# A change to a kernel

A Trainium2 kernel in Tile for eight cores. Each change is traced through the code before it is run; then its result is given, and at the end why.

## The inputs

From the reference program:

~~~python
D_MODEL = 1024
BATCH = 1
SEQ = 256
DEPTH = 2
GRID_W = 64
CTX_LEN = 256
N_MOD = 9
D_FF = int(math.ceil(8 * D_MODEL / 3 / 128)) * 128
FFN_RES = 0.5
ROPE_BASE = 10000.0
EPS = 1e-6
NEG_INF = -1e30
A_WIDTH = D_MODEL // 4
A_HEADS = 4
A_HEAD_DIM = A_WIDTH // A_HEADS
CHUNK = 128
B_WIDTH = D_MODEL // 2
B_HEADS = 4
B_V_DIM = B_WIDTH // B_HEADS
B_QK_DIM = B_V_DIM // 2
C_WIDTH = D_MODEL // 4
C_HEAD_DIM = 64
C_HEADS = C_WIDTH // C_HEAD_DIM
C_KV_HEADS = 2
C_GROUP = C_HEADS // C_KV_HEADS
WINDOW = 128
BLK = 128
D_MIX = A_WIDTH + B_WIDTH + C_WIDTH
W_UV_A = 2 * A_WIDTH
W_Q_B = B_HEADS * 2 * B_QK_DIM
W_Q_C = C_HEADS * C_HEAD_DIM
W_K_B = B_HEADS * 2 * B_QK_DIM
W_V_B = B_HEADS * B_V_DIM
W_K_C = C_KV_HEADS * C_HEAD_DIM
W_V_C = C_KV_HEADS * C_HEAD_DIM
IN_COLS = W_UV_A + W_Q_B + W_Q_C + W_K_B + W_V_B + W_K_C + W_V_C
KV_START = W_UV_A + W_Q_B + W_Q_C
KV_SPLITS = (W_K_B, W_K_B + W_V_B, W_K_B + W_V_B + W_K_C)
kernel_name = 'hybrid_diffusion_trunk'
def setup_float32(seed: int = 0) -> dict:
    key = jax.random.key(0)
    ks = jax.random.split(key, 19)
    f32 = jnp.float32
    nrm = lambda k, shape, s: jax.random.normal(k, shape, f32) * s
    return {
        'x': nrm(ks[0], (BATCH, SEQ, D_MODEL), 1.0),
        'c': nrm(ks[1], (BATCH, D_MODEL), 1.0),
        'ctx': nrm(ks[2], (BATCH, CTX_LEN, D_MODEL), 1.0),
        'c_ctx': nrm(ks[3], (D_MODEL,), 1.0),
        'w_mod': nrm(ks[4], (DEPTH, D_MODEL, N_MOD * D_MODEL), 0.5 * D_MODEL ** -0.5),
        'b_mod': nrm(ks[5], (DEPTH, N_MOD * D_MODEL), 0.01),
        'norm_pre': 1.0 + nrm(ks[6], (DEPTH, 3, D_MODEL), 0.02),
        'norm_post': 1.0 + nrm(ks[7], (DEPTH, 3, D_MODEL), 0.02),
        'ffn_w_gate': nrm(ks[8], (DEPTH, 2, D_MODEL, D_FF), D_MODEL ** -0.5),
        'ffn_w_up': nrm(ks[9], (DEPTH, 2, D_MODEL, D_FF), D_MODEL ** -0.5),
        'ffn_w_down': nrm(ks[10], (DEPTH, 2, D_FF, D_MODEL), D_FF ** -0.5),
        'w_in': nrm(ks[11], (DEPTH, D_MODEL, IN_COLS), D_MODEL ** -0.5),
        'w_out': nrm(ks[12], (DEPTH, D_MIX, D_MODEL), D_MIX ** -0.5),
        'gmlp_v_gain': 1.0 + nrm(ks[13], (DEPTH, A_HEADS, A_HEAD_DIM), 0.02),
        'gmlp_w_s': nrm(ks[14], (DEPTH, A_HEADS, CHUNK, CHUNK), CHUNK ** -0.5),
        'gmlp_b_s': nrm(ks[15], (DEPTH, A_HEADS, CHUNK), 0.02),
        'diff_lambda': nrm(ks[16], (DEPTH, 4, B_QK_DIM), 0.1),
        'diff_subln': 1.0 + nrm(ks[17], (DEPTH, B_V_DIM), 0.02),
        'swa_sink': nrm(ks[18], (DEPTH, C_HEADS), 0.5),
    }
def setup_float32(seed=0):
    import zlib
    import numpy as np
    out = dict(_drawn_inputs(seed))
    spreads = {}
    factors = {'norm_pre': 4.333,
     'norm_post': 5.449,
     'gmlp_v_gain': 8.0,
     'gmlp_b_s': 8.0,
     'diff_subln': 41.712,
     'swa_sink': 8.0}
    for name, (base, spread) in spreads.items():
        noise = np.random.default_rng([zlib.crc32(name.encode()), seed]).standard_normal(out[name].shape)
        drawn = base * np.exp(spread * noise) if base else spread * noise
        out[name] = __import__('jax').numpy.asarray(drawn.astype(out[name].dtype))
    for name, factor in factors.items():
        out[name] = (out[name] * factor).astype(out[name].dtype)
    return out
def setup_inputs():
    return {k: jnp.asarray(v).astype(jnp.bfloat16) for k, v in setup_float32(0).items()}
~~~

## The kernel

This version passes the check below.

~~~python
import math
import numpy as np
import concourse.bass as bass
from concourse import mybir
from concourse.masks import make_identity
from concourse.kernels.custom_comms.mesh import (
    tile_mesh_allgather_device,
    tile_mesh_alltoall_device,
    tile_mesh_reducescatter_device,
)
BF = mybir.dt.bfloat16
HF = mybir.dt.float16
F32 = mybir.dt.float32
ALU = mybir.AluOpType
ACTF = mybir.ActivationFunctionType
AX = mybir.AxisListType
GRP = [list(range(8))]
C8 = ("core_a", "core_b", "hbm")
AB = ("core_a", "core_b")
EPS = 1e-6
H, X = 0, 1
def input_shard_spec():
    return {
        "x": (None, C8, None),
        "ctx": (None, C8, None),
        "c": (None, C8),
        "c_ctx": (C8,),
        "w_mod": (None, C8, None),
        "ffn_w_gate": (None, None, None, C8),
        "ffn_w_up": (None, None, None, C8),
        "ffn_w_down": (None, None, C8, None),
        "gmlp_v_gain": (None, AB, None),
        "gmlp_w_s": (None, AB, None, None),
        "gmlp_b_s": (None, AB, None),
        "swa_sink": (None, AB),
    }
def _tables():
    pos = np.arange(256)
    inv = 10000.0 ** (-np.arange(16, dtype=np.float64) / 16)
    ar = (pos // 64)[None, :] * inv[:, None]
    ac = (pos % 64)[None, :] * inv[:, None]
    ang = np.concatenate([ar, ar, ac, ac], 0)
    cos = np.concatenate([np.cos(ang)] * 2, 0)
    sin = np.concatenate([np.sin(ang)] * 2, 0)
    sub = np.stack([(32 * np.arange(8)[:, None] + 16 * t + np.arange(16)[None, :]).ravel() for t in range(2)])
    bf = mybir.dt.np(BF)
    kcs = np.stack([cos, sin], 1).astype(np.float16)
    qcs = np.stack([np.stack([cos[:, s], sin[:, s]], 1) for s in sub]).astype(np.float16)
    mask = np.stack([np.where(np.abs(s[:, None] - pos[None, :]) <= 128, 0.0, -1e30) for s in sub]).astype(bf)
    R = np.zeros((128, 128), np.float32)
    for b in range(0, 128, 32):
        for i in range(16):
            R[b + i, b + 16 + i] = -1.0
            R[b + 16 + i, b + i] = 1.0
    return kcs, qcs, mask, np.ascontiguousarray(R.T).astype(bf)
def kernel(tc, ins, outs):
    nc = tc.nc
    ins = {k: v[tuple(slice(None) for _ in v.shape)] for k, v in ins.items()}
    kcs_np, qcs_np, mask_np, rot_np = _tables()
    d_kcs = nc.inline_tensor(kcs_np, name="t_kcs")
    d_qcs = nc.inline_tensor(qcs_np, name="t_qcs")
    d_mask = nc.inline_tensor(mask_np, name="t_mask")
    d_rot = nc.inline_tensor(rot_np, name="t_rot")
    d_id = nc.inline_tensor(np.eye(128, dtype=np.float32).astype(mybir.dt.np(BF)), name="t_id")
    import contextlib
    es = contextlib.ExitStack()
    with es:
        wp = es.enter_context(tc.sbuf_pool(name="w", bufs=1))
        sp = es.enter_context(tc.sbuf_pool(name="s", bufs=1))
        ps = es.enter_context(tc.psum_pool(name="ps", bufs=1))
        pid = nc.sync.partition_id()
        hd = pid // 2
        tt = pid % 2
        kv = pid // 4
        tv_ = nc.vector.partition_id() % 2
        def mmps(dt=F32):
            return ps.tile([128, 512 if dt == F32 else 1024], dt, name="mm", tag="mm", bufs=6)
        def stps():
            return ps.tile([128, 512], F32, name="st", tag="st", bufs=2)
        xin = wp.tile([64, 1024], BF, name="xin")
        nc.sync.dma_start(out=xin[0:32, :], in_=ins["ctx"][0])
        nc.sync.dma_start(out=xin[32:64, :], in_=ins["x"][0])
        cc = wp.tile([128, 2], BF, name="cc")
        nc.scalar.dma_start(out=cc[:, 0:1], in_=ins["c_ctx"].unsqueeze(1))
        nc.scalar.dma_start(out=cc[:, 1:2], in_=ins["c"].rearrange("a p -> p a"))
        ident = wp.tile([128, 128], BF, name="ident")
        nc.scalar.dma_start(out=ident[:], in_=d_id[:, :])
        wm = {}
        loads = []
        def ld(out, in_):
            i = nc.sync.dma_start(out=out, in_=in_)
            loads.append(i)
            return i
        def ld_mod(l, a, b):
            if l not in wm:
                wm[l] = wp.tile([128, 9216], BF, name=f"wm{l}", tag="wm")
            ld(wm[l][:, a:b], ins["w_mod"][l, :, a:b])
        ld_mod(0, 0, 3072)
        P1 = wp.tile([128, 128], BF, name="P1")
        P2 = wp.tile([128, 128], BF, name="P2")
        nc.gpsimd.memset(P1[:], 0.0)
        nc.gpsimd.memset(P2[:], 0.0)
        nc.scalar.dma_start(out=P1[0:72, :], in_=ins["b_mod"][0].rearrange("(t p) -> t p", p=128))
        nc.scalar.dma_start(out=P1[72:120, :], in_=ins["norm_pre"].rearrange("l s (k p) -> (l s k) p", p=128))
        nc.scalar.dma_start(out=P1[120:122, :], in_=ins["diff_subln"][:, :])
        nc.scalar.dma_start(out=P2[0:72, :], in_=ins["b_mod"][1].rearrange("(t p) -> t p", p=128))
        nc.scalar.dma_start(out=P2[72:120, :], in_=ins["norm_post"].rearrange("l s (k p) -> (l s k) p", p=128))
        nc.scalar.dma_start(out=P2[120:122, 0:64], in_=ins["gmlp_v_gain"].rearrange("l o c -> (l o) c"))
        wg, wu, wd = {}, {}, {}
        def ld_gu(l, j):
            for nm, d in (("ffn_w_gate", wg), ("ffn_w_up", wu)):
                t = wp.tile([128, 8, 352], BF, name=f"{nm}{l}{j}", tag=f"{nm}{(2 * l + j) % 3}")
                d[l, j] = t
                src = ins[nm][l, j].rearrange("(k p) f -> p k f", p=128)
                for a in (0, 4):
                    ld(t[:, a:a + 4, :], src[:, a:a + 4, :])
        def ld_d(l, j):
            t = wp.tile([128, 3, 1024], BF, name=f"wd{l}{j}", tag=f"wd{(2 * l + j) % 3}")
            wd[l, j] = t
            src = ins["ffn_w_down"][l, j]
            ld(t[:, 0:2, :], src[0:256, :].rearrange("(k p) m -> p k m", p=128))
            ld(t[0:96, 2, :], src[256:352, :])
        win = {}
        def ld_in(l):
            t = wp.tile([128, 8, 704], BF, name=f"win{l}", tag=f"win{l}")
            win[l] = t
            src = ins["w_in"][l].rearrange("(k p) f -> p k f", p=128)
            for o, n, s in (
                (128, 128, hd * 128 + 1280), (384, 128, hd * 128 + 1792), (640, 64, kv * 64 + 2304),
                (512, 64, kv * 64 + 2432), (0, 128, hd * 128 + 512), (320, 64, hd * 64 + 1024),
                (256, 64, hd * 64), (576, 64, hd * 64 + 256),
            ):
                ld(t[:, :, o:o + n], src[:, :, bass.ds(s, n)])
        wo = {}
        def ld_out(l):
            t = wp.tile([128, 4, 2, 1024], BF, name=f"wo{l}", tag=f"wo{l}")
            wo[l] = t
            src = ins["w_out"][l]
            ld(t[0:64, :, 0, :], src[0:256, :].rearrange("(h p) m -> p h m", p=64))
            ld(t[64:128, :, 0, :], src[768:1024, :].rearrange("(h p) m -> p h m", p=64))
            ld(t[:, :, 1, :], src[256:768, :].rearrange("(h p) m -> p h m", p=128))
        ld_gu(0, 0)
        ld_d(0, 0)
        ld_mod(0, 3072, 9216)
        kcs = wp.tile([128, 2, 256], HF, name="kcs")
        ld(kcs[:], d_kcs[:, :, :])
        qcs = wp.tile([128, 2, 128], HF, name="qcs")
        ld(qcs[:], d_qcs[bass.ds(tt, 1)].rearrange("o p a q -> (o p) a q"))
        maskt = wp.tile([128, 256], BF, name="maskt")
        ld(maskt[:], d_mask[bass.ds(tt, 1)].rearrange("o p q -> (o p) q"))
        rot = wp.tile([128, 128], BF, name="rot")
        ld(rot[:], d_rot[:, :])
        wsr = wp.tile([64, 2, 128], BF, name="wsr")
        bsb = wp.tile([64, 2, 64], BF, name="bsb")
        lamb = wp.tile([128, 2, 4, 64], BF, name="lamb")
        sinkb = wp.tile([128, 2], BF, name="sinkb")
        for l in range(2):
            wsrc = ins["gmlp_w_s"][l, 0].rearrange("(o t i) q -> t o i q", t=2, i=16)[bass.ds(tt, 1)]
            bsrc = ins["gmlp_b_s"][l, 0].rearrange("(o t i) -> t o i", t=2, i=16)[bass.ds(tt, 1)]
            for o in range(4):
                ld(wsr[16 * o:16 * o + 16, l, :], wsrc[:, o].rearrange("z i q -> (z i) q"))
                ld(bsb[:, l, 16 * o:16 * o + 16], bsrc[:, o].broadcast_to([64, 16]))
        ld(lamb[:], ins["diff_lambda"].rearrange("l f d -> (l f d)").unsqueeze(0).broadcast_to([128, 512]).rearrange("p (l f d) -> p l f d", l=2, f=4))
        ld(sinkb[:], ins["swa_sink"].rearrange("l o -> o l").broadcast_to([128, 2]))
        ld_in(0)
        ld_out(0)
        ld_gu(0, 1)
        ld_d(0, 1)
        ld_mod(1, 0, 4608)
        ld_mod(1, 4608, 9216)
        ld_gu(1, 0)
        ld_d(1, 0)
        ld_in(1)
        ld_out(1)
        ld_gu(1, 1)
        ld_d(1, 1)
        DEP = mybir.DependencyInfo(mybir.DependencyClass.Sync, mybir.DependencyReason.DATA)
        for i in range(4, len(loads)):
            tc.add_manual_dep(loads[i].ins, loads[i - 3].ins.name, DEP, reason="pace")
        ones = wp.tile([128, 128], BF, name="ones")
        nc.vector.memset(ones[:], 1.0 / 1024)
        identh = wp.tile([128, 128], HF, name="identh")
        nc.vector.tensor_copy(identh[:], ident[:])
        epst = wp.tile([128, 1], F32, name="epst")
        nc.vector.memset(epst[:], EPS)
        onesb = wp.tile([128, 128], BF, name="onesb")
        nc.vector.memset(onesb[:], 1.0 / 128)
        PT = []
        for P in (P1, P2):
            pt = mmps(BF)
            nc.tensor.transpose(pt[:, 0:128], P[:], ident[:])
            f = wp.tile([128, 128], F32, name="PT", tag=f"PT{len(PT)}")
            nc.vector.tensor_copy(f[:], pt[:, 0:128])
            PT.append(f)
        xr = []
        pt = mmps(BF)
        for k in range(8):
            nc.tensor.transpose(pt[:, k * 64:k * 64 + 64], xin[:, k * 128:k * 128 + 128], ident[0:64, 0:64])
        for g in range(2):
            t = wp.tile([128, 8, 32], F32, name=f"xr{g}", tag=f"xr{g}")
            nc.vector.tensor_copy(t[:], pt[:, 0:512].rearrange("p (k g t) -> p g k t", k=8, g=2)[:, g])
            xr.append(t)
        def xsig(out, x, e):
            nc.scalar.activation(e, e, ACTF.Ln, bias=1.0)
            nc.scalar.activation(e, e, ACTF.Exp, scale=-1.0)
            nc.vector.tensor_tensor(out, e, x, op=ALU.mult)
        sc = wp.tile([128, 2], HF, name="sc")
        th = sp.tile([128, 2], F32, name="th")
        nc.vector.tensor_scalar(th[:], cc[:], -44.0, None, op0=ALU.max)
        nc.scalar.activation(th[:], th[:], ACTF.Exp, scale=-1.0)
        xsig(sc[:], cc[:], th[:])
        A, B, G = {}, {}, {}
        def mod_part(l, j0, j1):
            n = (j1 - j0) * 16
            mp = mmps()
            for t in range(j0 * 8, j1 * 8):
                o = (t - j0 * 8) * 2
                nc.tensor.matmul(mp[:, o:o + 2], lhsT=wm[l][:, t * 128:t * 128 + 128], rhs=sc[:], start=True, stop=True)
            snd = sp.tile([128, n], F32, name="mods", tag="mods")
            nc.vector.tensor_copy(snd[:], mp[:, 0:n])
            rcv = sp.tile([128, 8, n], F32, name="modr", tag="modr")
            tile_mesh_allgather_device(tc, rcv[:], snd[:], "R p f -> S p R f", replica_groups=GRP)
            mv = wp.tile([128, n // 2, 2], F32, name="mv", tag=f"mv{l}{j0}")
            nc.vector.tensor_reduce(mv[:].rearrange("p a b -> p (a b)"), rcv[:].rearrange("p r n -> p n r"), axis=AX.X, op=ALU.add)
            nc.vector.tensor_tensor(mv[:], mv[:], PT[l][:, j0 * 8:j1 * 8].unsqueeze(2).to_broadcast([128, n // 2, 2]), op=ALU.add)
            for s in range(j0 // 3, j1 // 3):
                o = (3 * s - j0) * 8
                gpre = PT[0][:, 72 + l * 24 + s * 8:72 + l * 24 + s * 8 + 8]
                gpost = PT[1][:, 72 + l * 24 + s * 8:72 + l * 24 + s * 8 + 8]
                for g in range(2):
                    a = wp.tile([128, 8], F32, name="A", tag=f"A{l}{s}{g}")
                    nc.vector.scalar_tensor_tensor(a[:], mv[:, o + 8:o + 16, g], 1.0, gpre, op0=ALU.add, op1=ALU.mult)
                    gt = wp.tile([128, 8], F32, name="G", tag=f"G{l}{s}{g}")
                    nc.vector.scalar_tensor_tensor(gt[:], mv[:, o + 16:o + 24, g], 1.0 if s == 1 else 0.5, gpost, op0=ALU.mult, op1=ALU.mult)
                    A[l, s, g], B[l, s, g], G[l, s, g] = a[:], mv[:, o:o + 8, g], gt[:]
        def bc(a):
            return a.unsqueeze(2).to_broadcast([128, 8, 32])
        def bk(a):
            return a.unsqueeze(1).to_broadcast([128, 8, 32])
        def rsq(out, in_, scale=1.0):
            nc.scalar.activation(out, in_, ACTF.Ln, bias=epst[0:out.shape[0]], scale=scale)
            nc.scalar.activation(out, out, ACTF.Exp, scale=-0.5)
        def rstd_of(sq, tag):
            st = stps()
            for k in range(8):
                nc.tensor.matmul(st[:, 0:32], lhsT=ones[:], rhs=sq[:, k, :], start=(k == 0), stop=(k == 7))
            r = sp.tile([128, 32], F32, name="r", tag=tag)
            rsq(r[:], st[:, 0:32])
            return r
        def pre(g, l, s):
            sq = sp.tile([128, 8, 32], BF, name="sq", tag=f"sq{g}")
            nc.vector.tensor_tensor(sq[:], xr[g][:], xr[g][:], op=ALU.mult)
            z = sp.tile([128, 8, 32], F32, name="z", tag=f"z{g}")
            nc.vector.tensor_tensor(z[:], xr[g][:], bc(A[l, s, g]), op=ALU.mult)
            r = rstd_of(sq, f"r{g}")
            nc.vector.tensor_tensor(z[:], z[:], bk(r[:]), op=ALU.mult)
            y = sp.tile([128, 8, 32], HF, name="y", tag=f"y{g}")
            nc.vector.tensor_tensor(y[:], z[:], bc(B[l, s, g]), op=ALU.add)
            ag = sp.tile([128, 8, 8, 32], HF, name="ag", tag=f"ag{g}")
            tile_mesh_allgather_device(
                tc, ag[:].rearrange("p r k t -> p r (k t)"), y[:].rearrange("p k t -> p (k t)"),
                "R p f -> S p R f", replica_groups=GRP)
            return ag
        def post(g, l, s, y):
            sq = sp.tile([128, 8, 32], BF, name="sq", tag=f"sq{g}")
            if y.space == bass.MemoryType.PSUM:
                nc.scalar.activation(sq[:], y, ACTF.Square)
            else:
                nc.vector.tensor_tensor(sq[:], y, y, op=ALU.mult)
            z = sp.tile([128, 8, 32], F32, name="z", tag=f"z{g}")
            nc.vector.tensor_tensor(z[:], y, bc(G[l, s, g]), op=ALU.mult)
            r = rstd_of(sq, f"r{g}")
            nc.vector.tensor_tensor(z[:], z[:], bk(r[:]), op=ALU.mult)
            nc.vector.tensor_tensor(xr[g][:], xr[g][:], z[:], op=ALU.add)
        FT = ((0, 128), (128, 128), (256, 96))
        def ffn(g, l, j, ag):
            hT = sp.tile([128, 3, 256], HF, name="hT", tag=f"hT{g}")
            for f, (o, n) in enumerate(FT):
                p = mmps()
                for i, w in enumerate((wg, wu)):
                    for k in range(8):
                        nc.tensor.matmul(p[0:n, i * 256:i * 256 + 256], lhsT=w[l, j][:, k, o:o + n], rhs=ag[:, :, k, :],
                                         start=(k == 0), stop=(k == 7))
                th = sp.tile([128, 256], F32, name="tg", tag="tg", bufs=3)
                gc = sp.tile([128, 256], HF, name="gc", tag="gc", bufs=3)
                sg = sp.tile([128, 256], HF, name="sgm", tag="sgm", bufs=3)
                nc.vector.tensor_scalar(gc[0:n, :], p[0:n, 0:256], -44.0, None, op0=ALU.max)
                nc.scalar.activation(th[0:n, :], gc[0:n, :], ACTF.Exp, scale=-1.0)
                nc.scalar.activation(th[0:n, :], th[0:n, :], ACTF.Ln, bias=1.0)
                nc.scalar.activation(sg[0:n, :], th[0:n, :], ACTF.Exp, scale=-1.0)
                nc.vector.tensor_tensor(sg[0:n, :], sg[0:n, :], gc[0:n, :], op=ALU.mult)
                nc.vector.tensor_tensor(hT[0:n, f, :], sg[0:n, :], p[0:n, 256:512], op=ALU.mult)
            snd = sp.tile([128, 8, 8, 32], HF, name="snd", tag=f"snd{g}")
            for m in range(0, 8, 2):
                p = mmps()
                for i in range(2):
                    for f, (o, n) in enumerate(FT):
                        nc.tensor.matmul(p[:, i * 256:i * 256 + 256], lhsT=wd[l, j][0:n, f, (m + i) * 128:(m + i) * 128 + 128],
                                         rhs=hT[0:n, f, :], start=(f == 0), stop=(f == 2))
                dst = snd[:, :, m:m + 2, :].rearrange("p s k t -> p k s t")
                src = p[:, :].rearrange("p (k s t) -> p k s t", k=2, s=8)
                for i in range(2):
                    if i == 0:
                        nc.scalar.copy(dst[:, i], src[:, i])
                    else:
                        nc.vector.tensor_copy(dst[:, i], src[:, i])
            y = sp.tile([128, 8, 32], HF, name="ry", tag=f"ry{g}")
            tile_mesh_reducescatter_device(
                tc, y[:].rearrange("p k t -> p (k t)"), snd[:].rearrange("p s k t -> p (s k t)"),
                "R p (S f) -> S p f", replica_groups=GRP)
            return y[:]
        wsT, lam = {}, {}
        for l in range(2):
            pt = mmps(BF)
            nc.tensor.transpose(pt[:, 0:64], wsr[:, l, :], ident[0:64, 0:64])
            w = wp.tile([128, 64], BF, name="wsT", tag=f"wsT{l}")
            nc.vector.tensor_copy(w[:], pt[:, 0:64])
            wsT[l] = w
            li = 0.8 - 0.6 * math.exp(-0.3 * l)
            pr = sp.tile([128, 2, 64], F32, name="pr")
            nc.vector.tensor_tensor(pr[:], lamb[:, l, 0::2, :], lamb[:, l, 1::2, :], op=ALU.mult)
            e = sp.tile([128, 2], F32, name="e")
            nc.vector.tensor_reduce(e[:], pr[:], axis=AX.X, op=ALU.add)
            nc.scalar.activation(e[:], e[:], ACTF.Exp)
            nl = wp.tile([128, 1], F32, name="nl", tag=f"nl{l}")
            nc.vector.scalar_tensor_tensor(nl[:], e[:, 1:2], -li, e[:, 0:1], op0=ALU.add, op1=ALU.subtract)
            sg = wp.tile([128, 1], F32, name="sg", tag=f"sg{l}")
            nc.vector.tensor_scalar(sg[:], PT[0][:, 120 + l:121 + l], 1.0 - li, None, op0=ALU.mult)
            lam[l] = (nl, sg)
        sinkf = wp.tile([128, 2], F32, name="sinkf")
        nc.vector.tensor_copy(sinkf[:], sinkb[:])
        kT, kcT, vv = {}, {}, {}
        def proj(g, l, ag):
            W = win[l]
            full = not (g == H and l == 1)
            if l not in kT:
                kT[l] = sp.tile([128, 512], HF, name="kT", tag="kT")
                kcT[l] = sp.tile([128, 512], HF, name="kcT", tag="kcT")
                vv[l] = sp.tile([128, 4, 192], HF, name="vv", tag="vv")
            cs = slice(g * 256, g * 256 + 256)
            pk = mmps()
            for k in range(8):
                nc.tensor.matmul(pk[:, 0:256], lhsT=W[:, k, 128:256], rhs=ag[:, :, k, :], start=(k == 0), stop=(k == 7))
            for k in range(8):
                nc.tensor.matmul(pk[64:128, 256:512], lhsT=W[:, k, 640:704], rhs=ag[:, :, k, :], start=(k == 0), stop=(k == 7))
            if g == H:
                nc.scalar.copy(kT[l][:, cs], pk[:, 0:256])
                nc.vector.tensor_copy(kcT[l][64:128, cs], pk[64:128, 256:512])
            else:
                raw = sp.tile([128, 2, 256], HF, name="kraw", tag="kraw")
                nc.scalar.copy(raw[:, 0, :], pk[:, 0:256])
                nc.vector.tensor_copy(raw[64:128, 1, :], pk[64:128, 256:512])
                pr = mmps()
                nc.tensor.matmul(pr[:, 0:256], lhsT=rot[:], rhs=raw[:, 0, :], start=True, stop=True)
                nc.tensor.matmul(pr[64:128, 256:512], lhsT=rot[64:128, 64:128], rhs=raw[64:128, 1, :], start=True, stop=True)
                t1 = sp.tile([128, 2, 256], F32, name="t1", tag="t1")
                t2 = sp.tile([128, 2, 256], F32, name="t2", tag="t2")
                nc.vector.tensor_tensor(t1[:, 0, :], raw[:, 0, :], kcs[:, 0, :], op=ALU.mult)
                nc.vector.tensor_tensor(t2[:, 0, :], pr[:, 0:256], kcs[:, 1, :], op=ALU.mult)
                nc.vector.tensor_tensor(kT[l][:, cs], t1[:, 0, :], t2[:, 0, :], op=ALU.add)
                nc.vector.tensor_tensor(t1[64:128, 1, :], raw[64:128, 1, :], kcs[64:128, 0, :], op=ALU.mult)
                nc.vector.tensor_tensor(t2[64:128, 1, :], pr[64:128, 256:512], kcs[64:128, 1, :], op=ALU.mult)
                nc.vector.tensor_tensor(kcT[l][64:128, cs], t1[64:128, 1, :], t2[64:128, 1, :], op=ALU.add)
            r = {}
            if full:
                yq = sp.tile([128, 8, 8, 16], HF, name="yq", tag=f"yq{g}")
                nc.vector.tensor_copy(yq[:], ag[:, :, :, bass.ds(tv_ * 16, 16)])
                pq = mmps()
                for o, n, c0 in ((0, 128, 0), (128, 128, 256)):
                    for k in range(8):
                        nc.tensor.matmul(pq[:, o:o + n], lhsT=W[:, k, c0:c0 + 128], rhs=yq[:, :, k, :], start=(k == 0), stop=(k == 7))
                r["q"] = pq
            agt = sp.tile([128, 8, 256], HF, name="agt", tag="agt")
            nc.vector.tensor_copy(agt[:].rearrange("p k (r t) -> p k r t", r=8), ag[:].rearrange("p r k t -> p k r t"))
            pv = mmps()
            nv = 256 if full else 192
            for j in range(2):
                for k in range(8):
                    nc.tensor.matmul(pv[:, j * 256:j * 256 + nv], lhsT=agt[:, k, j * 128:j * 128 + 128],
                                     rhs=W[:, k, 384:384 + nv], start=(k == 0), stop=(k == 7))
            pv2 = pv[:].rearrange("p (j c) -> p j c", j=2)
            nc.scalar.copy(vv[l][:, 2 * g:2 * g + 2, :], pv2[:, :, 0:192])
            r["v"] = pv2
            return r
        def gelu(out, x, n, sh, tag):
            a = sp.tile([128] + sh, F32, name="ga", tag="ga" + tag)
            b = sp.tile([128] + sh, F32, name="gb", tag="gb" + tag)
            nc.scalar.activation(a[0:n], x, ACTF.Square)
            nc.vector.tensor_scalar(a[0:n], a[0:n], 0.044715, 1.0, op0=ALU.mult, op1=ALU.add)
            nc.vector.tensor_tensor(b[0:n], a[0:n], x, op=ALU.mult)
            nc.vector.tensor_scalar(b[0:n], b[0:n], -27.0, None, op0=ALU.max)
            nc.scalar.activation(b[0:n], b[0:n], ACTF.Exp, scale=-2.0 * math.sqrt(2.0 / math.pi))
            xsig(out, x, b[0:n])
        def attn(g, l, r):
            nk = 512 if g == X else 256
            nt = nk // 128
            pq, pv2 = r["q"], r["v"]
            osnd = sp.tile([128, 8, 2, 16], HF, name="osnd", tag="osnd")
            q = sp.tile([128, 2, 128], HF, name="q", tag="q")
            if g == H:
                nc.vector.tensor_copy(q[:, 0, :], pq[:, 0:128])
                nc.vector.tensor_copy(q[64:128, 1, :], pq[64:128, 128:256])
            else:
                raw = sp.tile([128, 2, 128], HF, name="qraw", tag="qraw")
                nc.vector.tensor_copy(raw[:, 0, :], pq[:, 0:128])
                nc.vector.tensor_copy(raw[64:128, 1, :], pq[64:128, 128:256])
                pr = mmps()
                nc.tensor.matmul(pr[:, 0:128], lhsT=rot[:], rhs=raw[:, 0, :], start=True, stop=True)
                nc.tensor.matmul(pr[64:128, 128:256], lhsT=rot[64:128, 64:128], rhs=raw[64:128, 1, :], start=True, stop=True)
                t1 = sp.tile([128, 2, 128], F32, name="t1q", tag="t1q")
                t2 = sp.tile([128, 2, 128], F32, name="t2q", tag="t2q")
                for sl, i in ((slice(0, 128), 0), (slice(64, 128), 1)):
                    nc.vector.tensor_tensor(t1[sl, i, :], raw[sl, i, :], qcs[sl, 0, :], op=ALU.mult)
                    nc.vector.tensor_tensor(t2[sl, i, :], pr[sl, i * 128:i * 128 + 128], qcs[sl, 1, :], op=ALU.mult)
                    nc.vector.tensor_tensor(q[sl, i, :], t1[sl, i, :], t2[sl, i, :], op=ALU.add)
            P = sp.tile([128, 3, 512], HF, name="P", tag="P")
            mx = sp.tile([128, 3], F32, name="mx", tag="mx")
            nm = sp.tile([128, 3], F32, name="nm", tag="nm")
            sm = sp.tile([128, 4], F32, name="sm", tag="sm")
            rc = sp.tile([128, 3], F32, name="rc", tag="rc")
            for m in range(3):
                S = mmps()
                if m < 2:
                    rows = slice(64 * m, 64 * m + 64)
                    nc.tensor.matmul(S[:, 0:nk], lhsT=q[rows, 0, :], rhs=kT[l][rows, 0:nk], start=True, stop=True)
                else:
                    rows = slice(64, 128)
                    nc.tensor.matmul(S[:, 0:nk], lhsT=q[rows, 1, :], rhs=kcT[l][rows, 0:nk], start=True, stop=(g == H))
                    if g == X:
                        nc.tensor.matmul(S[:, 256:512], lhsT=ident[:], rhs=maskt[:], start=False, stop=True)
                nc.vector.reduce_max(mx[:, m:m + 1], S[:, 0:nk], axis=AX.X)
                if m < 2:
                    nc.vector.tensor_scalar(nm[:, m:m + 1], mx[:, m:m + 1], -0.125, None, op0=ALU.mult)
                else:
                    nc.vector.tensor_scalar(nm[:, 2:3], mx[:, 2:3], 0.125, sinkf[:, l:l + 1], op0=ALU.mult, op1=ALU.max)
                    nc.vector.tensor_scalar(nm[:, 2:3], nm[:, 2:3], -1.0, None, op0=ALU.mult)
                    nc.scalar.activation(sm[:, 3:4], sinkf[:, l:l + 1], ACTF.Exp, bias=nm[:, 2:3])
                nc.scalar.activation(P[:, m, 0:nk], S[:, 0:nk], ACTF.Exp, bias=nm[:, m:m + 1], scale=0.125, accum_out=sm[:, m:m + 1])
            nc.vector.tensor_tensor(sm[:, 2:3], sm[:, 2:3], sm[:, 3:4], op=ALU.add)
            nc.vector.reciprocal(rc[:], sm[:, 0:3])
            nc.vector.tensor_tensor(rc[:, 1:2], rc[:, 1:2], lam[l][0][:], op=ALU.mult)
            nc.vector.tensor_scalar(P[:, 1, 0:nk], P[:, 1, 0:nk], rc[:, 1:2], None, op0=ALU.mult)
            nc.vector.scalar_tensor_tensor(P[:, 0, 0:nk], P[:, 0, 0:nk], rc[:, 0:1], P[:, 1, 0:nk], op0=ALU.mult, op1=ALU.add)
            nc.vector.tensor_scalar(P[:, 2, 0:nk], P[:, 2, 0:nk], rc[:, 2:3], None, op0=ALU.mult)
            wTs = []
            for i, m in enumerate((0, 2)):
                pt = mmps(HF)
                for j in range(nt):
                    nc.tensor.transpose(pt[:, j * 128:j * 128 + 128], P[:, m, j * 128:j * 128 + 128], identh[:])
                wT = sp.tile([128, 512], HF, name="wT", tag=f"wT{i}")
                if i == 0:
                    nc.vector.tensor_copy(wT[:, 0:nk], pt[:, 0:nk])
                else:
                    nc.scalar.copy(wT[:, 0:nk], pt[:, 0:nk])
                wTs.append(wT)
            po = mmps()
            for j in range(nt):
                nc.tensor.matmul(po[:, 0:128], lhsT=vv[l][:, j, 0:128], rhs=wTs[0][:, j * 128:j * 128 + 128], start=(j == 0), stop=(j == nt - 1))
            sqo = sp.tile([128, 128], BF, name="sqo", tag="sqo")
            nc.scalar.activation(sqo[:], po[:, 0:128], ACTF.Square)
            st = stps()
            nc.tensor.matmul(st[:, 0:128], lhsT=onesb[:], rhs=sqo[:], start=True, stop=True)
            ro = sp.tile([128, 128], F32, name="ro", tag="ro")
            rsq(ro[:], st[:, 0:128])
            nc.vector.scalar_tensor_tensor(osnd[:, :, 1, :], po[:, 0:128].rearrange("p (s i) -> p s i", s=8), lam[l][1][:],
                                           ro[:].rearrange("p (s i) -> p s i", s=8), op0=ALU.mult, op1=ALU.mult)
            pc = mmps()
            for j in range(nt):
                nc.tensor.matmul(pc[64:128, 0:128], lhsT=vv[l][:, j, 128:192], rhs=wTs[1][:, j * 128:j * 128 + 128], start=(j == 0), stop=(j == nt - 1))
            nc.scalar.copy(osnd[64:128, :, 0, :], pc[64:128, 0:128].rearrange("p (s i) -> p s i", s=8))
            u2 = sp.tile([64, 128], F32, name="u2", tag="u2")
            gelu(u2[:], pq[0:64, 128:256], 64, [128], "u")
            v2 = sp.tile([128, 2, 64], F32, name="v2", tag="v2")
            gelu(v2[:], pv2[:, :, 192:256], 128, [2, 64], "v")
            vs = sp.tile([128, 2, 64], F32, name="vs", tag="vs")
            nc.vector.tensor_tensor(vs[:], v2[:], v2[:], op=ALU.mult)
            vr = sp.tile([128, 2], F32, name="vr", tag="vr")
            nc.vector.tensor_reduce(vr[:], vs[:], axis=AX.X, op=ALU.add)
            rsq(vr[:], vr[:], 1.0 / 64)
            vn = sp.tile([128, 2, 64], HF, name="vn", tag="vn")
            nc.vector.tensor_tensor(vn[:], v2[:], vr[:].unsqueeze(2).to_broadcast([128, 2, 64]), op=ALU.mult)
            pm = mmps()
            for n in range(2):
                nc.tensor.matmul(pm[0:64, n * 64:n * 64 + 64], lhsT=vn[:, n, :], rhs=wsT[l][:], start=True, stop=True)
            mxd = sp.tile([64, 2, 64], F32, name="mxd", tag="mxd")
            nc.vector.scalar_tensor_tensor(mxd[:], pm[0:64, 0:128].rearrange("p (n q) -> p n q", n=2), PT[1][0:64, 120 + l:121 + l],
                                           bsb[:, l, :].unsqueeze(1).to_broadcast([64, 2, 64]), op0=ALU.mult, op1=ALU.add)
            nc.vector.tensor_tensor(osnd[0:64, :, 0, :], mxd[:].rearrange("p n (o i) -> p (n o) i", o=4),
                                    u2[:].rearrange("p (s i) -> p s i", s=8), op=ALU.mult)
            orcv = sp.tile([128, 8, 2, 16], HF, name="orcv", tag="orcv")
            tile_mesh_alltoall_device(tc, orcv[:].rearrange("p r w i -> p r (w i)"), osnd[:].rearrange("p s w i -> p s (w i)"),
                                      "R p S f -> S p R f", replica_groups=GRP)
            py = stps()
            for m in range(8):
                for hh in range(4):
                    for w in range(2):
                        nc.tensor.matmul(py[:, m * 32:m * 32 + 32], lhsT=wo[l][:, hh, w, m * 128:m * 128 + 128],
                                         rhs=orcv[:, 2 * hh:2 * hh + 2, w, :], start=(hh == 0 and w == 0), stop=(hh == 3 and w == 1))
            return py[:, 0:256].rearrange("p (k t) -> p k t", k=8)
        mod_part(0, 0, 3)
        ag = [None, None]
        for g in (H, X):
            ag[g] = pre(g, 0, 0)
        for l in range(2):
            for g in (H, X):
                y = ffn(g, l, 0, ag[g])
                if l == 0 and g == H:
                    mod_part(0, 3, 9)
                post(g, l, 0, y)
                ag[g] = pre(g, l, 1)
            for g in (H, X):
                r = proj(g, l, ag[g])
                if g == H and l == 1:
                    continue
                y = attn(g, l, r)
                post(g, l, 1, y)
                ag[g] = pre(g, l, 2)
            for g in ((H, X) if l == 0 else (X,)):
                y = ffn(g, l, 1, ag[g])
                if l == 0 and g == H:
                    mod_part(1, 0, 9)
                post(g, l, 2, y)
                if l == 0:
                    ag[g] = pre(g, 1, 0)
        xb = sp.tile([128, 8, 32], BF, name="xb")
        nc.vector.tensor_copy(xb[:], xr[X][:])
        pt = mmps(BF)
        for k in range(8):
            nc.tensor.transpose(pt[0:32, k * 128:k * 128 + 128], xb[:, k, :], ident[:])
        xo = sp.tile([32, 1024], BF, name="xo")
        nc.vector.tensor_copy(xo[:], pt[0:32, 0:1024])
        xall = wp.tile([32, 8, 1024], BF, name="xall", tag="wm")
        tile_mesh_allgather_device(tc, xall[:], xo[:], "R p f -> S p R f", replica_groups=GRP)
        nc.sync.dma_start(out=outs[0][0].rearrange("(r p) f -> p r f", p=32), in_=xall[:])
~~~

## The check

Each version is built for the chip and then run in the instruction-level simulator with its race detector on. The run must end, and the outputs must be finite and agree with the reference within bounds. A version can fail by a data race, a semaphore race, a deadlock, NaN or inf, wrong values, a read of memory that it has not written, or a refusal by the build. The simulator fills memory that was never written with NaN and refuses most reads of bytes that still belong to an earlier tile. Tile gives a tile its slot at its first write; tiles of one tag take their slots in the order in which the code first writes them, while other ready work may be reordered; a deadlock over slots is found when the kernel is built.

## Change 1, to the kernel above

~~~diff
--- before.py
+++ after.py
@@ -77,6 +77,7 @@
             return ps.tile([128, 512 if dt == F32 else 1024], dt, name="mm", tag="mm", bufs=6)
         def stps():
             return ps.tile([128, 512], F32, name="st", tag="st", bufs=2)
+        nc.scalar.preload_act_table_set("exp_and_others")
         xin = wp.tile([64, 1024], BF, name="xin")
         nc.sync.dma_start(out=xin[0:32, :], in_=ins["ctx"][0])
         nc.sync.dma_start(out=xin[32:64, :], in_=ins["x"][0])
@@ -200,15 +201,11 @@
             t = wp.tile([128, 8, 32], F32, name=f"xr{g}", tag=f"xr{g}")
             nc.vector.tensor_copy(t[:], pt[:, 0:512].rearrange("p (k g t) -> p g k t", k=8, g=2)[:, g])
             xr.append(t)
-        def xsig(out, x, e):
-            nc.scalar.activation(e, e, ACTF.Ln, bias=1.0)
-            nc.scalar.activation(e, e, ACTF.Exp, scale=-1.0)
-            nc.vector.tensor_tensor(out, e, x, op=ALU.mult)
         sc = wp.tile([128, 2], HF, name="sc")
         th = sp.tile([128, 2], F32, name="th")
-        nc.vector.tensor_scalar(th[:], cc[:], -44.0, None, op0=ALU.max)
-        nc.scalar.activation(th[:], th[:], ACTF.Exp, scale=-1.0)
-        xsig(sc[:], cc[:], th[:])
+        nc.scalar.activation(th[:], cc[:], ACTF.Tanh, scale=0.5)
+        nc.vector.tensor_scalar(th[:], th[:], 0.5, 0.5, op0=ALU.mult, op1=ALU.add)
+        nc.vector.tensor_tensor(sc[:], th[:], cc[:], op=ALU.mult)
         A, B, G = {}, {}, {}
         def mod_part(l, j0, j1):
             n = (j1 - j0) * 16
@@ -238,8 +235,12 @@
         def bk(a):
             return a.unsqueeze(1).to_broadcast([128, 8, 32])
         def rsq(out, in_, scale=1.0):
-            nc.scalar.activation(out, in_, ACTF.Ln, bias=epst[0:out.shape[0]], scale=scale)
-            nc.scalar.activation(out, out, ACTF.Exp, scale=-0.5)
+            t = sp.tile([128] + list(out.shape[1:]), F32, name="rsqt", tag=f"rsqt{out.shape[1]}", bufs=2)[:]
+            if scale == 1.0:
+                nc.vector.tensor_scalar(t, in_, EPS, None, op0=ALU.add)
+            else:
+                nc.vector.tensor_scalar(t, in_, scale, EPS, op0=ALU.mult, op1=ALU.add)
+            nc.gpsimd.tensor_scalar(out, t, -0.5, None, op0=ALU.pow)
         def rstd_of(sq, tag):
             st = stps()
             for k in range(8):
@@ -282,14 +283,10 @@
                         nc.tensor.matmul(p[0:n, i * 256:i * 256 + 256], lhsT=w[l, j][:, k, o:o + n], rhs=ag[:, :, k, :],
                                          start=(k == 0), stop=(k == 7))
                 th = sp.tile([128, 256], F32, name="tg", tag="tg", bufs=3)
-                gc = sp.tile([128, 256], HF, name="gc", tag="gc", bufs=3)
-                sg = sp.tile([128, 256], HF, name="sgm", tag="sgm", bufs=3)
-                nc.vector.tensor_scalar(gc[0:n, :], p[0:n, 0:256], -44.0, None, op0=ALU.max)
-                nc.scalar.activation(th[0:n, :], gc[0:n, :], ACTF.Exp, scale=-1.0)
-                nc.scalar.activation(th[0:n, :], th[0:n, :], ACTF.Ln, bias=1.0)
-                nc.scalar.activation(sg[0:n, :], th[0:n, :], ACTF.Exp, scale=-1.0)
-                nc.vector.tensor_tensor(sg[0:n, :], sg[0:n, :], gc[0:n, :], op=ALU.mult)
-                nc.vector.tensor_tensor(hT[0:n, f, :], sg[0:n, :], p[0:n, 256:512], op=ALU.mult)
+                gs = sp.tile([128, 256], F32, name="gs", tag="gs", bufs=3)
+                nc.scalar.activation(th[0:n, :], p[0:n, 0:256], ACTF.Tanh, scale=0.5)
+                nc.vector.scalar_tensor_tensor(gs[0:n, :], th[0:n, :], 1.0, p[0:n, 0:256], op0=ALU.add, op1=ALU.mult)
+                nc.vector.scalar_tensor_tensor(hT[0:n, f, :], gs[0:n, :], 0.5, p[0:n, 256:512], op0=ALU.mult, op1=ALU.mult)
             snd = sp.tile([128, 8, 8, 32], HF, name="snd", tag=f"snd{g}")
             for m in range(0, 8, 2):
                 p = mmps()
@@ -384,13 +381,11 @@
             return r
         def gelu(out, x, n, sh, tag):
             a = sp.tile([128] + sh, F32, name="ga", tag="ga" + tag)
-            b = sp.tile([128] + sh, F32, name="gb", tag="gb" + tag)
             nc.scalar.activation(a[0:n], x, ACTF.Square)
             nc.vector.tensor_scalar(a[0:n], a[0:n], 0.044715, 1.0, op0=ALU.mult, op1=ALU.add)
-            nc.vector.tensor_tensor(b[0:n], a[0:n], x, op=ALU.mult)
-            nc.vector.tensor_scalar(b[0:n], b[0:n], -27.0, None, op0=ALU.max)
-            nc.scalar.activation(b[0:n], b[0:n], ACTF.Exp, scale=-2.0 * math.sqrt(2.0 / math.pi))
-            xsig(out, x, b[0:n])
+            nc.vector.tensor_tensor(a[0:n], a[0:n], x, op=ALU.mult)
+            nc.scalar.activation(a[0:n], a[0:n], ACTF.Tanh, scale=math.sqrt(2.0 / math.pi))
+            nc.vector.scalar_tensor_tensor(out, a[0:n], 1.0, x, op0=ALU.add, op1=ALU.mult)
         def attn(g, l, r):
             nk = 512 if g == X else 256
             nt = nk // 128
@@ -470,13 +465,15 @@
             nc.scalar.copy(osnd[64:128, :, 0, :], pc[64:128, 0:128].rearrange("p (s i) -> p s i", s=8))
             u2 = sp.tile([64, 128], F32, name="u2", tag="u2")
             gelu(u2[:], pq[0:64, 128:256], 64, [128], "u")
+            nc.vector.tensor_scalar(u2[:], u2[:], 0.5, None, op0=ALU.mult)
             v2 = sp.tile([128, 2, 64], F32, name="v2", tag="v2")
             gelu(v2[:], pv2[:, :, 192:256], 128, [2, 64], "v")
             vs = sp.tile([128, 2, 64], F32, name="vs", tag="vs")
             nc.vector.tensor_tensor(vs[:], v2[:], v2[:], op=ALU.mult)
             vr = sp.tile([128, 2], F32, name="vr", tag="vr")
             nc.vector.tensor_reduce(vr[:], vs[:], axis=AX.X, op=ALU.add)
-            rsq(vr[:], vr[:], 1.0 / 64)
+            rsq(vr[:], vr[:], 0.25 / 64)
+            nc.vector.tensor_scalar(vr[:], vr[:], 0.5, None, op0=ALU.mult)
             vn = sp.tile([128, 2, 64], HF, name="vn", tag="vn")
             nc.vector.tensor_tensor(vn[:], v2[:], vr[:].unsqueeze(2).to_broadcast([128, 2, 64]), op=ALU.mult)
             pm = mmps()
~~~

### Trace

1. The diff in order:
   - New first instruction on the Scalar queue: `nc.scalar.preload_act_table_set("exp_and_others")`. It has no tile operand.
   - `xsig` is removed. `th` and `sc` are now made by Tanh, a Vector affine and a Vector multiply.
   - `rsq`: Ln/Exp on Scalar becomes a Vector add into new tiles `rsqt32`, `rsqt128`, `rsqt2` (bufs=2), then a Pool `pow`. `epst` loses its readers.
   - `ffn`: tags `gc` and `sgm` go, tag `gs` (fp32, [128,256], bufs=3) comes.
   - `gelu`: tags `gbu` and `gbv` go; the result is twice the gelu.
   - `attn`: `u2` is halved; the `vr` scale becomes 0.25/64, followed by a multiply by 0.5.
   - Collectives, DMAs, matmuls and their PSUM tags are untouched.

2. Preload. Does any function left in the kernel fall outside the named set? The Scalar functions remaining are Exp, Tanh, Square and copy; every Ln site (`xsig`, `rsq`, `ffn`) is deleted. The Trainium skill's ScalarE page puts tanh beside exp in `exp_and_others`, has cheap filler functions in every set, and says the back end loads a set before each activation that needs one. A different set for Square would cost time only. Whether the builder has this method under that name is not shown in the printed lines; nothing printed contradicts it.

3. `sc`. `th` first gets tanh(c/2) from `cc[:]`, a bf16 SBUF tile filled by two DMAs; `th` is then 0.5·tanh+0.5 = sigmoid(c), and `sc` = th·cc = silu(c). The old path clamped at -44 ahead of its Exp and Ln. Tanh saturates at ±1, so no clamp is needed. Shapes are all [128,2], and `sc` is still fp16 when the `mod_part` matmuls read it. Is `xsig` called anywhere afterwards? Its two callers were this block and `gelu`, and both are rewritten.

4. `rsq`, shape by shape.
   - `rstd_of`: out `r[:]` is [128,32], in is `st[:, 0:32]`, PSUM. t is [128,32], tag `rsqt32`. Vector reads PSUM and writes fp32 SBUF; Pool reads t and writes `r`, both SBUF.
   - `ro`: [128,128], tag `rsqt128`, in `st[:, 0:128]` in PSUM, again read by Vector only.
   - `vr`: [128,2], tag `rsqt2`, in and out the same SBUF tile; Vector reads `vr` into t before Pool overwrites it, and Tile orders that write after the read.

   GpSimd cannot reach PSUM, so is any Pool operand there? `nc.gpsimd.tensor_scalar(out, t, -0.5, None, op0=ALU.pow)` has t from `sp` and out among `r`, `ro`, `vr`, all from `sp`. None is. The Trainium skill does not say which ALU operations GpSimd accepts, so the legality of `pow` there rests on the builder; it has no printed precedent.

5. Values and ordering in `rsq`. (mean + 1e-6)^-0.5 equals exp(-0.5·ln(mean + 1e-6)), the old formula. The base is a sum of squares plus 1e-6, strictly positive, so pow yields no NaN. The `scale == 1.0` branch adds EPS; the other computes in·scale+EPS. Slots: first trip of tag `rsqt32` (H pre) takes slot 0, second (X pre) slot 1, third waits for the Pool read of the first. That Pool instruction needs only its own t and a free `r{g}`, whose previous reader is an earlier Vector multiply. No cycle forms. In `rstd_of` the `st` slot is released once Vector has read it.

6. `epst` is still written by `nc.vector.memset` and never read. An unread tile is harmless; its 32 bytes remain.

7. `ffn`. Is there an instruction with two PSUM tensor inputs, where the second would read as zeros? `gs`: in0 `th` (SBUF), in1 `p[0:n, 0:256]` (PSUM). `hT`: in0 `gs` (SBUF), in1 `p[0:n, 256:512]` (PSUM). One each.
   Arithmetic: (tanh(g/2)+1)·g·0.5·up = silu(g)·up. For f=0,1 n=128, for f=2 n=96; each write covers [0:n], and the down matmuls read `hT[0:n, f, :]`, the same rows. Gate scores stay fp32 now rather than fp16, so no precision is lost. At large negative g, tanh+1 rounds to about 1e-7 or 0, a tiny absolute error.
   Scalar's Tanh and Vector's multiply read the same bank of `p`. Tile serializes two engines on one bank of a tensor, so no collision is open.

8. `gelu`. a = x²; a = 0.044715a+1; a = a·x; a = tanh(0.79788·a); out = (a+1)·x = 2·gelu(x). x is PSUM once per instruction: `pq[0:64, 128:256]` and `pv2[:, :, 192:256]`. Tile a is [128,128] for "u", used at [0:64], and [128,2,64] for "v"; outs are [64,128] and [128,2,64]. No exp remains to overflow.

9. Factors of two. `u2` is halved at once: gelu(u). `v2` = 2G, `vs` = 4G², the sum times 0.25/64 is mean G², plus EPS unchanged, then pow gives 1/rms, then `vr`·0.5. `vn` = 2G·0.5/rms = G/rms. Does anything else read `v2` or `vs`? Only those lines.

10. Space, per partition, with 32-byte padding. `wp`: FFN weights 33792+18432, `wm` 18432, `win` 22528, `wo` 32768, everything else 13216: 139168. `sp` after the change: 69664 without `rsqt`, plus 256+1024+64 = 71008. Total 210176 against about 208 KiB, leaving about 2,650.
   The change itself: `gs` 3072 replaces `gc`+`sgm` 1536+1536; `rsqt` 1344 replaces `gbu`+`gbv` 1024. Growth is 320 bytes. Buffers inside the collective helpers are not printed, but their calls are unchanged; 320 bytes fits the margin that shows.

11. Remaining hazard: a Pool op beside a Vector op in a 2-port mode only blocks on the shared port. Pool descriptor generation or memsets are likewise delayed, not corrupted. Pool reads t that Vector wrote, across engines, and Tile supplies that wait.

12. Weighing. No value, shape, slot or memory fault follows from the printed lines. The riskiest new access is the Pool `pow` on `t`; t being SBUF, fully written by the preceding Vector instruction over the same shape, closes its data side. Left over are builder acceptance of that operation and of the preload call, and the thin space margin. The forecast is a pass.

Verdict before the run: it passes the check (chance of passing: 87 in 100).

### Result

The version was refused by the build.

~~~text
AssertionError: tensor_scalar on nc.gpsimd: op0=pow and op1=bypass must each be one of bypass, add, subtract, mult, max, min, is_equal, is_gt, is_ge, is_le, is_lt, the Pool engine's TENSOR_SCALAR op set (neuron-cc: NCC_IXCG966 "Instruction engine check failed (Pool)"; a bit-vector op pair is a Vector-engine-only form there, NCC_IBIR766). not_equal and the bit-vector ops run on nc.vector.tensor_scalar; divide, pow, mod and abs_max on neither engine's tensor_scalar
~~~

## Trying a fix

The message refuses `op0=pow` in a `tensor_scalar` on `nc.gpsimd`; `op1=bypass` is allowed. The only printed line with `ALU.pow` is the last line of `rsq`, which change 1 added. Steps 4 and 12 left its legality open. `rstd_of`, `ro` and `vr` all go through that line, so one mend covers them. Moving it to `nc.vector` would not help, since the message excludes pow from either engine's `tensor_scalar`. A repair has to supply t^-0.5 from accepted operations. `t` already holds the scaled input plus EPS, so Ln of `t` followed by Exp with scale -0.5 gives it, by the formula the passing kernel used. The Vector affine, the Tanh forms and the preload stay.

~~~diff
--- before.py
+++ after.py
@@ -241,5 +241,6 @@
             else:
                 nc.vector.tensor_scalar(t, in_, scale, EPS, op0=ALU.mult, op1=ALU.add)
-            nc.gpsimd.tensor_scalar(out, t, -0.5, None, op0=ALU.pow)
+            nc.scalar.activation(t, t, ACTF.Ln)
+            nc.scalar.activation(out, t, ACTF.Exp, scale=-0.5)
         def rstd_of(sq, tag):
             st = stps()
~~~

Both activations are used by the passing kernel, and `t` is positive fp32 in SBUF, fully written before Ln. No pow remains. No tile is added, so the total of step 10 stands, with its unprinted helper buffers still a risk. Ln lies outside what the preload was chosen for, which may cost table loads and tests how the build places them beside an explicit preload. A space refusal could also have been hidden. Neither seems likely. Chance of passing: 90 in 100.

The patched version passed the check.

The pass confirms that the `pow` line was the fault and that Ln then Exp on `t` meets the bounds; the patched version was not run on a chip. The patch cures the fault for the check. It gives up part of the change: `rsq` leaves Pool, and Ln returns to Scalar beside the preload of `exp_and_others`. No other printed line uses `ALU.pow`.

## Why change 1 failed

The deciding rule comes from the message: an engine's `tensor_scalar` takes only its own listed operations, and an `ALU` member outside that list is refused at build, whatever its tiles, values or order. Before the change `rsq` was two Scalar activations, and every `tensor_scalar` in the kernel stood on Vector with `mult`, `add` or `max`, so the rule was met.

On a chip. The build refuses this version, so no program exists and nothing reaches a chip.

The trace in hindsight. Step 4 reached the guilty line, checked that no Pool operand lies in PSUM, and then wrote that legality "rests on the builder". Step 12 let "t being SBUF, fully written" close "its data side" and forecast a pass at 87, although the op itself had been tested against nothing.

What was assumed is that an `ALU` member valid somewhere is valid in Pool's `tensor_scalar`. The printed code gave the warning: the passing kernel's only direct Pool compute calls are `memset`, and `pow` appears nowhere in it. The allowed set itself is only in the message, so the open question of legality should have lowered the chance.

The growth of 320 bytes in step 10 and the factors of two in step 9 hold. Step 2's doubt about the preload name is answered by the patched version, which keeps that line and passes.

To carry over. When a change gives an engine's instruction a new operation, check the op against the set that this engine accepts for that exact instruction form: here `pow` is refused in `tensor_scalar` on GpSimd and on Vector alike, and an operand that is in SBUF and fully written does not make the op legal.
